# Re-staging the attention score and row-maximum pipeline across head boundaries, with the key projection moved ahead of the query projection for the next head

A Trainium2 kernel in raw Bass, reviewed for correctness before it was run.

## The reference

~~~python
import jax, jax.numpy as jnp
from jax import lax
import numpy as np
D_MODEL = 1024
BATCH = 1
SEQ = 128
DEPTH = 2
DEC_BATCH = 1
DEC_SEQ = 1024
PAST_LEN = 128
GRID_W = 64
EPS = 1e-6
N_BRANCH = 3
FN_WIDTH = D_MODEL // 4
FN_GROUPS = 4
POOL_WINDOWS = (2, 4, 8, 16)
POOL_WIDTH = D_MODEL // 4
POOL_GC = POOL_WIDTH // len(POOL_WINDOWS)
N_HEADS = 8
QK_NOPE = D_MODEL // 16
QK_ROPE = D_MODEL // 32
V_DIM = D_MODEL // 16
Q_RANK = D_MODEL // 4
KV_RANK = D_MODEL // 8
ATT_WIDTH = N_HEADS * V_DIM
ROPE_THETA = 10000.0
Q_BLOCK = 128
IN_SIZES = (FN_WIDTH, FN_WIDTH, POOL_WIDTH, POOL_WIDTH, Q_RANK, KV_RANK, QK_ROPE, ATT_WIDTH, N_BRANCH * D_MODEL)
IN_WIDTH = sum(IN_SIZES)
kernel_name = "hybrid_fourier_pool_mla_diffusion_step"
def _rmsnorm(x, g):
    xf = x.astype(jnp.float32)
    r = lax.rsqrt(jnp.mean(xf * xf, axis=-1, keepdims=True) + EPS)
    return (xf * r).astype(x.dtype) * g
def _split_cols(p):
    parts, off = [], 0
    for s in IN_SIZES:
        parts.append(p[..., off:off + s])
        off += s
    return parts
def _axial_rope(L, dtype):
    rows = L // GRID_W
    t = jnp.arange(L)
    row = jnp.repeat(jnp.arange(rows), GRID_W).astype(jnp.float32)
    col = (t % GRID_W).astype(jnp.float32)
    half = QK_ROPE // 2
    freqs = ROPE_THETA ** (-jnp.arange(0, half, 2, dtype=jnp.float32) / half)
    ar = row[:, None] * freqs
    ac = col[:, None] * freqs
    cos = jnp.concatenate([jnp.cos(ar), jnp.cos(ar), jnp.cos(ac), jnp.cos(ac)], axis=-1)
    sin = jnp.concatenate([jnp.sin(ar), jnp.sin(ar), jnp.sin(ac), jnp.sin(ac)], axis=-1)
    return cos.astype(dtype), sin.astype(dtype)
def _rot_half(x):
    h = x.shape[-1] // 2
    return jnp.concatenate([-x[..., h:], x[..., :h]], axis=-1)
def _apply_rope(x, cos, sin):
    half = QK_ROPE // 2
    rx = jnp.concatenate([_rot_half(x[..., :half]), _rot_half(x[..., half:])], axis=-1)
    return x * cos + rx * sin
def _fourier_mix(u):
    B, L, _ = u.shape
    ug = u.reshape(B, L, FN_GROUPS, FN_WIDTH // FN_GROUPS).astype(jnp.float32)
    f = jnp.fft.fft2(ug, axes=(1, 3), norm="ortho").real
    return f.reshape(B, L, FN_WIDTH).astype(u.dtype)
def _pool_mix(u, pool_w, pool_scale):
    B, L, _ = u.shape
    uf = u.astype(jnp.float32)
    cs = jnp.concatenate([jnp.zeros((B, 1, POOL_WIDTH), jnp.float32), jnp.cumsum(uf, axis=1)], axis=1)
    t = jnp.arange(L)
    outs = []
    for gi, w in enumerate(POOL_WINDOWS):
        left = w // 2
        right = w - 1 - left
        lo = jnp.clip(t - left, 0, L - 1)
        hi = jnp.clip(t + right, 0, L - 1)
        cnt = (hi - lo + 1).astype(jnp.float32)
        csg = cs[..., gi * POOL_GC:(gi + 1) * POOL_GC]
        outs.append((csg[:, hi + 1] - csg[:, lo]) / cnt[None, :, None])
    pooled = (jnp.concatenate(outs, axis=-1) - uf).astype(u.dtype)
    pg = pooled.reshape(B, L, len(POOL_WINDOWS), POOL_GC)
    mixed = jnp.einsum('blgc,gcd->blgd', pg, pool_w).reshape(B, L, POOL_WIDTH)
    return mixed * pool_scale
def _block_attention(q, k, v):
    B, Lq, H, Dq = q.shape
    nb = Lq // Q_BLOCK
    qb = q.reshape(B, nb, Q_BLOCK, H, Dq).transpose(1, 0, 2, 3, 4)
    scale = Dq ** -0.5
    def one(qblk):
        s = jnp.einsum('bqhd,bkhd->bhqk', qblk, k, preferred_element_type=jnp.float32) * scale
        p = jax.nn.softmax(s, axis=-1).astype(v.dtype)
        return jnp.einsum('bhqk,bkhd->bqhd', p, v)
    o = lax.map(one, qb)
    return o.transpose(1, 0, 2, 3, 4).reshape(B, Lq, H, v.shape[-1])
def _layer(h, mod, w, rope, ctx):
    B, L, _ = h.shape
    shift, scale, gate = jnp.split(mod, 3, axis=-1)
    xn = _rmsnorm(h, w['norm_g']) * (1.0 + scale[..., None, :]) + shift[..., None, :]
    a_in, a_z, b_in, b_z, q_lat, kv_lat, k_rope, c_z, g_all = _split_cols(xn @ w['w_in'])
    ya = (_fourier_mix(a_in) * jax.nn.silu(a_z)) @ w['w_br_a']
    yb = (_pool_mix(b_in, w['pool_w'], w['pool_scale']) * jax.nn.silu(b_z)) @ w['w_br_b']
    q = (_rmsnorm(q_lat, w['q_norm_g']) @ w['w_q_up']).reshape(B, L, N_HEADS, QK_NOPE + QK_ROPE)
    q_nope, q_rope = q[..., :QK_NOPE], q[..., QK_NOPE:]
    ckv = _rmsnorm(kv_lat, w['kv_norm_g'])
    if rope is not None:
        cos, sin = rope
        q_rope = _apply_rope(q_rope, cos[:, None, :], sin[:, None, :])
        k_rope_p = _apply_rope(k_rope, cos, sin)
    else:
        k_rope_p = k_rope
    q_full = jnp.concatenate([q_nope, q_rope], axis=-1)
    if ctx is not None:
        ckv_all = jnp.concatenate([ckv, ctx[0]], axis=1)
        kr_all = jnp.concatenate([k_rope_p, ctx[1]], axis=1)
    else:
        ckv_all, kr_all = ckv, k_rope_p
    Lk = ckv_all.shape[1]
    kv = (ckv_all @ w['w_kv_up']).reshape(B, Lk, N_HEADS, QK_NOPE + V_DIM)
    k_nope, v = kv[..., :QK_NOPE], kv[..., QK_NOPE:]
    k = jnp.concatenate([k_nope, jnp.broadcast_to(kr_all[:, :, None, :], (B, Lk, N_HEADS, QK_ROPE))], axis=-1)
    o = _block_attention(q_full, k, v).reshape(B, L, ATT_WIDTH)
    yc = (o * jax.nn.silu(c_z)) @ w['w_br_c']
    g = jax.nn.sigmoid(g_all).reshape(B, L, N_BRANCH, D_MODEL)
    y = g[:, :, 0] * ya + g[:, :, 1] * yb + g[:, :, 2] * yc
    h_new = h + gate[..., None, :] * (y @ w['w_out'])
    return h_new, ckv, k_rope
def setup_inputs(seed: int = 0) -> dict:
    key = jax.random.key(seed)
    ks = jax.random.split(key, 24)
    f32 = jnp.float32
    def nrm(k, shape, s):
        return jax.random.normal(k, shape, f32) * s
    return {
        'x_prompt': nrm(ks[0], (BATCH, SEQ, D_MODEL), 1.0),
        'x_sample': nrm(ks[1], (DEC_BATCH, DEC_SEQ, D_MODEL), 1.0),
        'cache_ckv': nrm(ks[2], (DEC_BATCH, DEPTH, PAST_LEN, KV_RANK), 1.0),
        'cache_krope': nrm(ks[3], (DEC_BATCH, DEPTH, PAST_LEN, QK_ROPE), 1.0),
        'c': nrm(ks[4], (DEC_BATCH, D_MODEL), 1.0),
        'c_ctx': nrm(ks[5], (D_MODEL,), 1.0),
        'norm_g': 1.0 + nrm(ks[6], (DEPTH, D_MODEL), 0.02),
        'w_mod': nrm(ks[7], (DEPTH, D_MODEL, 3 * D_MODEL), 0.5 * D_MODEL ** -0.5),
        'b_mod': nrm(ks[8], (DEPTH, 3 * D_MODEL), 0.01),
        'w_in': nrm(ks[9], (DEPTH, D_MODEL, IN_WIDTH), D_MODEL ** -0.5),
        'pool_w': nrm(ks[10], (DEPTH, len(POOL_WINDOWS), POOL_GC, POOL_GC), POOL_GC ** -0.5),
        'pool_scale': 1.0 + nrm(ks[11], (DEPTH, POOL_WIDTH), 0.02),
        'q_norm_g': 1.0 + nrm(ks[12], (DEPTH, Q_RANK), 0.02),
        'w_q_up': nrm(ks[13], (DEPTH, Q_RANK, N_HEADS * (QK_NOPE + QK_ROPE)), Q_RANK ** -0.5),
        'kv_norm_g': 1.0 + nrm(ks[14], (DEPTH, KV_RANK), 0.02),
        'w_kv_up': nrm(ks[15], (DEPTH, KV_RANK, N_HEADS * (QK_NOPE + V_DIM)), KV_RANK ** -0.5),
        'w_br_a': nrm(ks[16], (DEPTH, FN_WIDTH, D_MODEL), FN_WIDTH ** -0.5),
        'w_br_b': nrm(ks[17], (DEPTH, POOL_WIDTH, D_MODEL), POOL_WIDTH ** -0.5),
        'w_br_c': nrm(ks[18], (DEPTH, ATT_WIDTH, D_MODEL), ATT_WIDTH ** -0.5),
        'w_out': nrm(ks[19], (DEPTH, D_MODEL, D_MODEL), D_MODEL ** -0.5),
        'final_norm_g': 1.0 + nrm(ks[20], (D_MODEL,), 0.02),
    }
def reference(x_prompt, x_sample, cache_ckv, cache_krope, c, c_ctx, norm_g, w_mod, b_mod, w_in, pool_w,
              pool_scale, q_norm_g, w_q_up, kv_norm_g, w_kv_up, w_br_a, w_br_b, w_br_c, w_out, final_norm_g):
    rope = _axial_rope(x_sample.shape[1], x_sample.dtype)
    hp, hs = x_prompt, x_sample
    ckv_list, kr_list = [], []
    for l in range(DEPTH):
        w = {'norm_g': norm_g[l], 'w_in': w_in[l], 'pool_w': pool_w[l], 'pool_scale': pool_scale[l],
             'q_norm_g': q_norm_g[l], 'w_q_up': w_q_up[l], 'kv_norm_g': kv_norm_g[l], 'w_kv_up': w_kv_up[l],
             'w_br_a': w_br_a[l], 'w_br_b': w_br_b[l], 'w_br_c': w_br_c[l], 'w_out': w_out[l]}
        mod_ctx = jax.nn.silu(c_ctx) @ w_mod[l] + b_mod[l]
        mod_lat = jax.nn.silu(c) @ w_mod[l] + b_mod[l]
        hp, ckv_l, kr_l = _layer(hp, mod_ctx, w, None, None)
        ckv_list.append(ckv_l)
        kr_list.append(kr_l)
        hs, _, _ = _layer(hs, mod_lat, w, rope, (cache_ckv[:, l], cache_krope[:, l]))
    y_prompt = _rmsnorm(hp, final_norm_g)
    y_sample = _rmsnorm(hs, final_norm_g)
    new_ckv = jnp.stack(ckv_list, axis=1)
    new_krope = jnp.stack(kr_list, axis=1)
    return (y_prompt, y_sample, new_ckv, new_krope)
_drawn_inputs = setup_inputs
def setup_inputs(seed=0):
    import zlib
    import numpy as np
    out = dict(_drawn_inputs(seed))
    spreads = {}
    factors = {'cache_ckv': 8.0,
     'cache_krope': 8.0,
     'norm_g': 2.944,
     'b_mod': 3.979,
     'pool_scale': 8.0,
     'q_norm_g': 8.0,
     'w_q_up': 2.746,
     'kv_norm_g': 2.918,
     'final_norm_g': 2.947}
    for name, (base, spread) in spreads.items():
        noise = np.random.default_rng([zlib.crc32(name.encode()), seed]).standard_normal(out[name].shape)
        drawn = base * np.exp(spread * noise) if base else spread * noise
        out[name] = __import__('jax').numpy.asarray(drawn.astype(out[name].dtype))
    for name, factor in factors.items():
        out[name] = (out[name] * factor).astype(out[name].dtype)
    return out
~~~

## The kernel before

This version passed the check below.

Parts that the change does not touch are left out, as marked.

~~~python
import numpy as np
from concourse import mybir
from concourse.alu_op_type import AluOpType as ALU
F32 = mybir.dt.float32
F32R = mybir.dt.float32r
ACT = mybir.ActivationFunctionType
AX = mybir.AxisListType
P = 128
D = 1024
DEPTH = 2
SEQ = 128
LAT = 1024
PAST = 128
TOK = LAT + SEQ
TT = TOK // P
KF = D // P
CH = 384
NCH = TOK // CH
CT = CH // P
HEADS = 8
NOPE, ROPE, VDIM = 64, 32, 64
QR, KVR = 256, 128
KEYS = LAT + PAST + SEQ
KS = KEYS // P
EPS = 1e-6
GRID_W = 64
WINDOWS = (2, 4, 8, 16)
COL_AIN, COL_AZ, COL_BIN, COL_BZ, COL_Q, COL_KV, COL_CZ, COL_G = 0, 256, 512, 768, 1024, 1280, 1440, 1952
LATENT = QR + KVR + 32
TOK_UNITS = tuple((COL_AIN + P * i, P) for i in range(2)) + tuple((COL_Q + P * i, min(P, LATENT - P * i)) for i in range(4))
FEAT_COLS = tuple(COL_BIN + P * i for i in range(2)) + tuple(COL_AZ + P * i for i in range(2)) \
    + tuple(COL_BZ + P * i for i in range(2)) + tuple(COL_CZ + P * i for i in range(4))
PAD = 8
SAMPLE0, PROMPT0, POOLW = PAD, PAD + LAT + 2 * PAD, LAT + SEQ + 4 * PAD
KVW = 224
def make_tables():
    n = np.arange(P)
    def cs(r, length, scale):
        ang = 2 * np.pi * ((n[:, None] * (8 * n[None, :] + r)) % length) / length if length == LAT \
            else 2 * np.pi * ((n[:, None] * n[None, :]) % length) / length
        return np.cos(ang) * scale, np.sin(ang) * scale
    big, small = 1 / np.sqrt(LAT * 64.0), 1 / np.sqrt(SEQ * 64.0)
# ... lines 43 to 55 left out
    m = np.arange(64)
    ang = 2 * np.pi * ((m[:, None] * m[None, :]) % 64) / 64
    chan = np.zeros((P, 3, P))
    for g in (0, 64):
# ... lines 60 to 64 left out
    t = np.arange(LAT)
    ar = (t // GRID_W).astype(np.float32)[:, None] * freqs
    ac = (t % GRID_W).astype(np.float32)[:, None] * freqs
    cos = np.concatenate([np.cos(ar), np.cos(ar), np.cos(ac), np.cos(ac)], 1)
    sin = np.concatenate([np.sin(ar), np.sin(ar), np.sin(ac), np.sin(ac)], 1)
    sign = np.tile(np.r_[-np.ones(8), np.ones(8)], 2)
# ... lines 71 to 86 left out
def bank_plan():
# ... lines 88 to 94 left out
    for l in range(DEPTH):
# ... lines 96 to 101 left out
        add(l, "chan", 0, 6, 6)
        add(l, "attn", 6, 2, len(attention_items()))
        add(l, "score", 0, 5, HEADS * (3 * TT - 2))
        add(l, "mixed", 5, 1, HEADS * GROUPS)
        add(l, "gate", 0, 3, 3 * 3 * KF)
# ... lines 107 to 122 left out
GATE_ROWS = 17
BRANCH_TILES = ((0, 2), (2, 4), (4, 8))
LATER = [(0, m) for m in range(16, 24)] + [(l, m) for l in range(1, DEPTH) for m in range(24)]
OUT_COLS = ((0, 256), (256, 640), (640, 1024))
OUT_TILES = ((4, 6), (0, 3), (3, 6))
OUT_DEST = (0, 1, 2, 3, 4, 5, 0, 1)
NORM_IN_OUT = {5: (0, 0, 3), 6: (0, 3, 6), 7: (0, 6, 8)}
NORM_IN_ROWS = {1: 1, 4: 2}
# ... lines 131 to 134 left out
    n0 = later(GATE_ROWS)[0]
    return ("later", n) if n < n0 else ("last", n - n0)
TILES = HEADS * TT
GROUPS = 5
K_CHUNKS = ((0, 512), (512, 768), (768, 1280))
K_PLACES = (0, 512, 0)
def parts(m):
    return 1 if m % TT == 8 else 3
def score_item(m, c):
    h, j = divmod(m, TT)
    return h * (3 * TT - 2) + 3 * j + c
STEPS = TILES + 3
PE_STEP = (("turn", 0), ("score", 0), ("mix", 0), ("turn", 1), ("score", 1), ("mix", 1),
           ("turn", 2), ("score", 2), ("mix", 2))
DVE_STEP = (("beside", 0), ("unmix", 0), ("low", 0), ("sum", 0), ("max", 0), ("low", 1),
            ("max", 1), ("low", 2))
GATE_STEPS = (TILES - TT + 2, TILES - TT + 4)
BESIDE_STEPS = (1, 2, 3, 4, 5, 6)
def mix_slots(s):
    slots = [None, None, None]
    h, j = divmod(s, TT)
    if j in (3, 5, 7) and h < HEADS:
        slots[1], slots[2] = (h, (j - 3) // 2, (0, 1)), (h, (j - 3) // 2, (2, 3, 4))
    if j in (4, 6, 8) and h < HEADS:
        slots = [(h, (j - 4) // 2, (5,)), (h, (j - 4) // 2, (6, 7)), (h, (j - 4) // 2, (8,))]
    if h and j == 0:
        slots[1], slots[2] = (h - 1, 3, (0, 1)), (h - 1, 3, (2, 3, 4))
    if h and j == 1:
        slots = [(h - 1, 3, (5,)), (h - 1, 3, (6, 7)), (h - 1, 3, (8,))]
    if h and j == 2:
        slots[1] = (h - 1, 4, (0,))
    return slots
VALUE_PARTS = ((0, 9), (9, 10))
def new_values(s):
    h, j = divmod(s, TT)
    return (h // 2, j - 1) if h % 2 == 0 and 0 < h < HEADS and j in (1, 2) else None
def turned(m, c):
    if not 0 <= m < TILES:
        return None
    if parts(m) == 3:
        return c
    return 0 if c == 2 else None
def mixed_in(s):
    for slot in mix_slots(s):
        if slot and (slot[2][-1] == 8 or slot[1] == 4):
            return slot[:2]
    return None
def beside(s):
    h, j = divmod(s, TT)
    if j in BESIDE_STEPS and h + 1 < HEADS:
        n = BESIDE_STEPS.index(j)
        return [("qk"[n // 3], h + 1, n % 3)]
    return []
def attention_items():
    order = [(kind, 0, i) for kind in "kq" for i in range(3)]
    for s in range(STEPS):
        if 1 <= s <= TILES:
            order += [("t", s - 1, g) for g in range(parts(s - 1))]
        order += beside(s)
    return {key: n for n, key in enumerate(order)}
def hybrid_step(nc, x_prompt, x_sample, cache_ckv, cache_krope, c, c_ctx, norm_g, w_mod, b_mod, w_in,
                pool_w, pool_scale, q_norm_g, w_q_up, kv_norm_g, w_kv_up, w_br_a, w_br_b, w_br_c,
                w_out, final_norm_g, tab, y_prompt, y_sample, new_ckv, new_krope, park_hi, park_lo, rows_mid):
    plan = bank_plan()
    base = 16512
    class Region:
        def __init__(self, start, size):
            self.at, self.end = start, start + size
        def put(self, name, shape, dt=F32):
            t = nc.alloc_sbuf_tensor_at(name, [P] + shape, dt, offset=self.at)
# ... lines 205 to 227 left out
    XB = r.put("branch_high_ab", [2, TOK], F32R)
# ... lines 229 to 256 left out
    BR = region("br").put("branch", [KF, TOK])
    BS = region("br").put("branch_split", [KF, TOK], F32R)
# ... lines 259 to 266 left out
    XH = r.put("xn_high", [KF, TOK], F32R)
    XL = r.put("xn_low", [KF, TOK], F32R)
    r = region("xy")
    qhatT = r.put("qhatT", [2, TOK], F32R)
    V = r.put("values", [KS, HEADS * VDIM])
# ... lines 272 to 278 left out
    XR = r.put("spectrum", [2, 2, 6, P])
    H = region("r2").put("rows", [TT, D])
    Y = region("r2").put("merged", [KF, TOK])
# ... lines 282 to 288 left out
    PT = r.put("probsT", [2, 2, 9, 2 * P], F32R)
# ... lines 290 to 292 left out
    U = r.put("dft_u", [8, 256])
# ... lines 294 to 322 left out
    PS = nc.alloc_psum_tensor("ps", [P, 8, 512], F32)
    sems = {}
    def S(name):
        if name not in sems:
            sems[name] = nc.alloc_semaphore(name)
# ... lines 328 to 331 left out
    SMALL = 16 * 13
    attn = attention_items()
    def item(l, phase, n):
        first, banks, start = plan[(l, phase)]
# ... lines 336 to 357 left out
    def split_unit(key, srcs, dest, release):
        nonlocal n_split
        unit(key, srcs, n_split, None)
        split_plan.append((unit_at[key], dest, last_in.get(dest)))
        last_in[dest] = release
# ... lines 363 to 365 left out
    for m in range(16):
        unit(("mod", 0, m), [(0, KF, wcols(w_mod, 0, m * P))], None, (0, "mod", m))
    for l in range(DEPTH):
        for u, (c0, width) in enumerate(TOK_UNITS):
# ... lines 370 to 374 left out
        for u in range(3 * KF):
# ... lines 376 to 380 left out
            for n in (later(u) if l == 0 else ()):
                lm, m = LATER[n]
                unit(("later", n), [(0, KF, wcols(w_mod, lm, m * P))], None, (16 * (n + 1),))
        for u in range(8):
            split_unit(("out", l, u), [(0, KF, wcols(w_out, l, u * P))], OUT_DEST[u],
# ... lines 386 to 412 left out
    def turned_place(m, gg, part):
        h, j = divmod(m, TT)
        if j == 8:
            return PTp[:, part:part + 1, :]
# ... lines 417 to 424 left out
    def load_units(sp, lo, hi):
        for n in range(lo, hi):
            srcs = units[n][0]
            if n >= 4:
                _, k, release = units[n - 4]
                if k is not None:
                    sp.wait_ge(S("split_low"), k + 1)
                elif len(release) == 1:
                    sp.wait_ge(S("mod_sum"), release[0])
                else:
# ... lines 435 to 437 left out
    def load_branch(sp, l, u):
        b3, j = divmod(u, KF)
        k0, k1 = BRANCH_TILES[b3]
        sp.dma_start(wbr[:, u % 2, 0:k1 - k0, :], wcols((w_br_a, w_br_b, w_br_c)[b3], l, j * P))\
# ... lines 442 to 450 left out
    Y_PIECES = [(ch, j) for ch in range(NCH) for j in range(KF - 1)] + [(ch, KF - 1) for ch in range(NCH)]
# ... lines 452 to 458 left out
    def _(sp):
# ... lines 460 to 481 left out
        for l in range(DEPTH):
# ... lines 483 to 495 left out
            sp.dma_start(kvk[:, 8, 0:KVR], cache_ckv[0, l]).then_inc(S("small_in"), 16)
            for off in (128, 160, 192):
                sp.dma_start(kvk[:, 8, off:off + ROPE], cache_krope[0, l]).then_inc(S("small_in"), 16)
            if l:
                for dst, src in ((q_scale, "q_scale"), (pool_mat, "vec_zero")):
                    sp.dma_start(dst[:], tab[src]).then_inc(S("const_in"), 16)
            sp.wait_ge(S("const_in"), 48 + 32 * l)
            for g in range(4):
                o = 64 * (g % 2)
                sp.dma_start(pool_mat[o:o + 64, g // 2, o:o + 64], pool_w[l, g]).then_inc(S("small_in"), 16)
            load_units(sp, unit_at[("feat", l, 2)], unit_at[("feat", l, 9)] + 1)
            sp.wait_ge(S("lat_ready"), l + 1)
            sp.dma_start(new_ckv[0, l], kvk[:, 9, 0:KVR]).then_inc(S("stored"), 16)
            sp.dma_start(new_krope[0, l], kvk[:, 9, KVR:KVR + ROPE]).then_inc(S("stored"), 16)
            sp.wait_ge(S("parked"), 16 * 6 * (l + 1))
            filled(sp, l, "feat", 29)
            sp.dma_start(seq_dft[:], tab["seq_dft"]).then_inc(S("dft_in"), 16)
            sp.dma_start(chan_dft[:], tab["chan_dft"]).then_inc(S("dft_in"), 16)
            filled(sp, l, "attn", attn[("k", HEADS - 1, 2)])
            load_units(sp, unit_at[("gate", l, 0)], unit_at[("gate", l, 1)] + 1)
            for u in range(2):
                load_branch(sp, l, u)
            def back(full, parked, k0, k1, name, ch=None):
                sl = slice(0, TOK) if ch is None else slice(ch * CH, (ch + 1) * CH)
                sp.dma_start(full[:, k0:k1, sl].bitcast(F32), parked[:, k0:k1, sl]).then_inc(S(name), 16)
            filled(sp, l, "score", (HEADS - 1) * (3 * TT - 2) - 1)
            sp.wait_ge(S("v_ready"), HEADS * (l + 1))
            back(XH, park_hi, 0, KF, "xn_high_back")
            back(XL, park_lo, 3, 4, "xn_back")
            filled(sp, l, "score", HEADS * (3 * TT - 2) - 1)
            back(XL, park_lo, 0, 3, "xn_back")
            back(XL, park_lo, 4, 6, "xn_back")
            filled(sp, l, "attn", attn[("t", TILES - 2, 2)])
            for ch in range(NCH):
                back(XL, park_lo, 6, KF, f"xn_back{ch}", ch)
            at_unit = unit_at[("gate", l, 1)] + 1
            filled(sp, l, "mixed", HEADS * GROUPS - 1)
            for u in range(2, 3 * KF):
# ... lines 534 to 536 left out
                load_units(sp, at_unit, unit_at[("gate", l, u)] + 1)
                at_unit = max(at_unit, unit_at[("gate", l, u)] + 1)
            filled(sp, l, "branch", 3 * (3 * KF - 3) + 2)
            load_branch(sp, l, 3 * KF - 1)
# ... lines 541 to 564 left out
    def _(act):
# ... lines 566 to 573 left out
        def squares(l, ch, out=xhat):
            if l and out is not xhat:
                act.wait_ge(S("rows_added"), 3 * TT * l)
            if l * NCH + ch:
                act.wait_ge(S("roots"), l * NCH + ch)
            for tt in range(CT):
                t = ch * CT + tt
                if tt and out is not xhat:
                    act.wait_ge(S("squares"), (l * NCH + ch) * CT + tt)
                if l == 0:
# ... lines 584 to 591 left out
        def norm_values(l, ch, f0, f1):
            for f in range(f0, f1):
# ... lines 594 to 597 left out
                if f == 0:
                    act.wait_ge(S("scale_ready"), l + 1)
                parts = cond_parts(ch)
                for i, (cond, c0, c1) in enumerate(parts):
                    ins = a.activation(vtmp[:, n % 3, c0:c1], PS[:, b, c0:c1], ACT.Identity,
                                       bias=modT[:, l % 2, f, cond:cond + 1], scale=scaleT[:, f, cond:cond + 1])
                    if i == len(parts) - 1:
                        ins.then_inc(bank_free[b], 1)
        read_out(act, 0, "vec", 0)
# ... lines 607 to 614 left out
        for l in range(DEPTH):
# ... lines 616 to 689 left out
            def exps(m, c):
                if c == 0:
                    act.wait_ge(S("negmax"), l * TILES + m + 1)
                    if m >= 2:
                        filled(act, l, "attn", attn[("t", m - 2, parts(m - 2) - 1)])
                n = score_item(m, c)
                b = filled(act, l, "score", n)
                w = CH if parts(m) == 3 else P
                a.activation((P0, P1)[m % 2][:, c * CH:c * CH + w], PS[:, b, 0:w], ACT.Exp,
                             bias=negmax[:, m % 2:m % 2 + 1], accum_out=partsum[:, m % 2, c:c + 1])\
                    .then_inc(bank_free[b], 1)
            def turned_high(m, gg):
                h, j = divmod(m, TT)
                b = filled(act, l, "attn", attn[("t", m, gg)])
                if m == 0 and gg == 0:
                    act.wait_ge(S("stored"), 32 * (l + 1))
                if gg == 0:
                    if j < 8 and h * 4 + j // 2 >= 2:
                        hh, gr = divmod(h * 4 + j // 2 - 2, 4)
                        filled(act, l, "mixed", hh * GROUPS + gr)
                    if j == 8 and h:
                        filled(act, l, "mixed", h * GROUPS - 1)
                n = parts(m)
                ins = a.activation(turned_place(m, gg, 0), PS[:, b, 0:n * P].rearrange("p (k c) -> p k c", k=n), ACT.Copy)
                if gg == n - 1:
                    if j < 8 and j % 2 == 0 and h * 4 + j // 2 >= 2:
                        hh, gr = divmod(h * 4 + j // 2 - 2, 4)
                        act.wait_ge(S("gated"), (l * HEADS + hh) * GROUPS + gr + 1)
                    if j == 8 and h:
# ... lines 719 to 721 left out
            def lift(hh, gr):
                G = hh * GROUPS + gr
                w = 2 * P if gr < 4 else P
                b = filled(act, l, "mixed", G)
                if l * HEADS * GROUPS + G:
                    act.wait_ge(S("gated"), l * HEADS * GROUPS + G)
                rows = slice(VDIM * (hh % 2), VDIM * (hh % 2) + VDIM)
                lows = slice(VDIM * (1 - hh % 2), VDIM * (1 - hh % 2) + VDIM)
                a.activation(mixed_out[rows, 0:w], PS[lows, b, 0:w], ACT.Copy).then_inc(S("lifted"), 1)
            def beside_high(kind, h, i):
                if kind == "q":
                    sl = slice(i * CH, (i + 1) * CH)
                    read_out(act, l, "attn", attn[(kind, h, i)])
                    if h >= 2 and i == 0:
                        filled(act, l, "score", (h - 1) * (3 * TT - 2) - 1)
                    a.activation(qT[:, h % 2, 0, sl], qtmp[:, i % 2, :], ACT.Copy).then_inc(S("q_high"), 1)
                elif kind == "k":
                    b = filled(act, l, "attn", attn[(kind, h, i)])
                    c0, c1 = K_CHUNKS[i]
                    o = K_PLACES[i]
                    act.wait_ge(S("q_low"), (l * HEADS + h) * 3 + (3 if h else 0))
                    if i == 2:
                        act.wait_ge(S("k_low"), (l * HEADS + h) * 3 + 1)
                    elif l * HEADS + h:
                        act.wait_ge(S("k_low"), (l * HEADS + h) * 3)
                    a.activation(ktmp[0:NOPE, o:o + c1 - c0], PS[0:NOPE, b, 0:c1 - c0], ACT.Copy).then_inc(bank_free[b], 1)
            def values_high(pair, part):
                k0, k1 = VALUE_PARTS[part]
                if pair:
                    filled(act, l, "mixed", 2 * pair * GROUPS - 2 + part)
                else:
                    for n in (KS - 2, KS - 1):
                        read_out(act, l, "val", n)
                    filled(act, l, "seq", 11)
                a.activation(vh[:, k0:k1, 0:4:3, :], pair_values(pair, k0, k1), ACT.Copy).then_inc(S("v_high"), 1)
            for i in range(3):
                beside_high("k", 0, i)
            values_high(0, 0)
            values_high(0, 1)
            for i in range(3):
                beside_high("q", 0, i)
            for s in range(STEPS):
                if s and mixed_in(s - 1):
                    lift(*mixed_in(s - 1))
                for c in range(3):
                    if turned(s - 1, c) is not None:
                        turned_high(s - 1, turned(s - 1, c))
                    if s < TILES and c < parts(s):
                        exps(s, c)
                    if c == 0 and s:
                        for it in beside(s - 1):
                            if it[0] == "q":
                                beside_high(*it)
                for it in beside(s):
                    if it[0] == "k":
                        beside_high(*it)
                if new_values(s):
                    values_high(*new_values(s))
# ... lines 780 to 784 left out
            def branch_weights_high(u):
                k0, k1 = BRANCH_TILES[u // KF]
                act.wait_ge(S(f"branch_in{u % 2}"), 16 * (l * 3 * KF // 2 + u // 2 + 1))
                a.activation(wbr_high[:, u % 2, 0:k1 - k0, :], wbr[:, u % 2, 0:k1 - k0, :], ACT.Copy)\
                    .then_inc(S("wbr_high"), 1)
            act.wait_ge(S("q_low"), HEADS * 3 * (l + 1))
            branch_tile_high(0)
            branch_tile_high(1)
# ... lines 793 to 849 left out
    def _(pool):
# ... lines 851 to 868 left out
        for l in range(DEPTH):
# ... lines 870 to 908 left out
            def values_low(pair, part):
# ... lines 910 to 913 left out
                g.tensor_tensor(vh[:, k0:k1, 1:3, :], pair_values(pair, k0, k1), vh[:, k0:k1, 0:4:3, :].bitcast(F32),
                                ALU.subtract).then_inc(S("v_ready"), 1)
            def q_low(h, i):
                own_done()
                done["q_low"] += 1
                pool.wait_ge(S("q_high"), (l * HEADS + h) * 3 + i + 1)
                sl = slice(i * CH, (i + 1) * CH)
                g.tensor_tensor(qT[:, h % 2, 1, sl], qtmp[:, i % 2, :], qT[:, h % 2, 0, sl].bitcast(F32), ALU.subtract)\
                    .then_inc(S("q_low"), 1)
            def k_split(h, i):
                own_done()
# ... lines 925 to 931 left out
                g.tensor_tensor(kT[0:NOPE, h % 2, 1, c0:c1], x, kT[0:NOPE, h % 2, 0, c0:c1].bitcast(F32), ALU.subtract)\
                    .then_inc(S("k_low"), 1)
            def gated(hh, gr):
                own_done()
                done["gated"] += 1
                G = hh * GROUPS + gr
# ... lines 938 to 1035 left out
    def _(dve):
# ... lines 1037 to 1078 left out
        def mod_products(n):
            nu = unit_at[("later", n)]
            arrived(dve, nu)
            for k in range(KF):
                for cond in range(2):
                    acc = mod_sums[:, n % 2, cond, :]
                    w = raw[:, nu % 4, k, :]
                    if k == 0:
                        v.tensor_scalar(acc, w, silu_c[:, k, cond:cond + 1], None, ALU.mult).then_inc(S("mod_sum"), 1)
                    else:
                        dve.wait_ge(S("mod_sum"), 16 * n + 2 * k + cond - 1)
# ... lines 1090 to 1111 left out
        for l in range(DEPTH):
# ... lines 1113 to 1218 left out
            for h in range(2):
                dve.wait_ge(S("wq_high"), l * HEADS + h + 1)
                for hi, lo, src in head_columns(h):
                    ins = v.tensor_tensor(lo, src, hi.bitcast(F32), ALU.subtract)
                ins.then_inc(S("wq_ready"), 1)
            for n in range(4):
                b = filled(dve, l, "turn", 10 + n)
                w = min(CH, KEYS - CH * n)
                sl = slice(CH * n, CH * n + w)
                dve.wait_ge(S("kr_high"), 4 * l + n + 1)
                v.tensor_tensor(kT[NOPE:, 0, 1, sl], PS[NOPE:, b, 0:w], kT[NOPE:, 0, 0, sl].bitcast(F32), ALU.subtract)\
                    .then_inc(bank_free[b], 1)
            def query_values(h, i):
                b = filled(dve, l, "attn", attn[("q", h, i)])
                n = (l * HEADS + h) * 3 + i
                if n > 1:
                    dve.wait_ge(S("q_low"), n - 1 if i else n)
                if i == 0:
                    dve.wait_ge(S("k_low"), (l * HEADS + h) * 3 + (0 if h else 3))
                sl = slice(i * CH, (i + 1) * CH)
                v.tensor_tensor(qtmp[:, i % 2, :], PS[:, b, 0:CH], q_scale[:, sl], ALU.mult).then_inc(bank_free[b], 1)
            for n in range(6):
                kt, part = n // 3, n % 3
                b = filled(dve, l, "chan", n)
                z = BR[:, kt, 0:LAT].rearrange("p (m r) -> p r m", r=8)
                pb = PS[:, b, :].rearrange("p (r m) -> p r m", r=4)
                if part == 0:
                    ins = v.tensor_tensor(z[:, 0:4, :], pb, z[:, 0:4, :], ALU.mult)
                elif part == 1:
                    v.tensor_tensor(z[:, 4, :], pb[:, 0, :], z[:, 4, :], ALU.mult)
                    for r3 in range(3):
                        ins = v.tensor_tensor(z[:, 5 + r3, :], pb[:, 1 + r3, ::-1], z[:, 5 + r3, :], ALU.mult)
                else:
                    zp = BR[:, kt, LAT:TOK]
                    ins = v.tensor_tensor(zp, PS[:, b, 0:P], zp, ALU.mult)
                ins.then_inc(bank_free[b], 1)
            for i in range(3):
                query_values(0, i)
            def maxes(m, c):
                b = filled(dve, l, "score", score_item(m, c))
                w = CH if parts(m) == 3 else P
                v.tensor_reduce(partmax[:, m % 2, c:c + 1], PS[:, b, 0:w], AX.X, ALU.max).then_inc(S("partmax"), 1)
            def negmaxes(m):
                dve.wait_ge(S("partmax"), l * HEADS * (3 * TT - 2) + score_item(m, parts(m) - 1) + 1)
                if m >= 2:
                    read_out(dve, l, "score", score_item(m - 2, parts(m - 2) - 1))
                v.tensor_reduce(negmax[:, m % 2:m % 2 + 1], partmax[:, m % 2, 0:parts(m)], AX.X, ALU.max, negate=True)\
                    .then_inc(S("negmax"), 1)
            def turned_low(m, gg):
                b = filled(dve, l, "attn", attn[("t", m, gg)])
                dve.wait_ge(S("pt_high"), l * HEADS * (3 * TT - 2) + score_item(m, gg) + 1)
                n = parts(m)
                v.tensor_tensor(turned_place(m, gg, 1), PS[:, b, 0:n * P].rearrange("p (k c) -> p k c", k=n),
                                turned_place(m, gg, 0).bitcast(F32), ALU.subtract).then_inc(bank_free[b], 1)
            def sum_inverses(m):
                read_out(dve, l, "score", score_item(m, parts(m) - 1))
                g = l * TILES + m
                v.tensor_reduce(rowsum[:, m % 2:m % 2 + 1], partsum[:, m % 2, 0:parts(m)], AX.X, ALU.add)\
                    .then_inc(S("rowsum"), 1)
                dve.wait_ge(S("rowsum"), g + 1)
                if m >= 2:
                    filled(dve, l, "attn", attn[("t", m - 2, parts(m - 2) - 1)])
                v.reciprocal(sum_inv[:, m % 2:m % 2 + 1], rowsum[:, m % 2:m % 2 + 1]).then_inc(S("sum_inv"), 1)
            def unmix(hh, gr):
                G = hh * GROUPS + gr
                g = l * HEADS * GROUPS + G
                w = 2 * P if gr < 4 else P
                b = filled(dve, l, "mixed", G)
                dve.wait_ge(S("lifted"), g + 1)
                rows = slice(VDIM * (hh % 2), VDIM * (hh % 2) + VDIM)
                v.tensor_tensor(mixed_out[rows, 0:w], PS[rows, b, 0:w], mixed_out[rows, 0:w], ALU.add)\
                    .then_inc(bank_free[b], 1)
            maxes(0, 0)
            maxes(0, 1)
            for s in range(STEPS):
                if s < TILES:
                    maxes(s, parts(s) - 1)
                    negmaxes(s)
                for what, c in DVE_STEP:
                    if what == "sum" and 1 <= s <= TILES:
                        sum_inverses(s - 1)
                    if what == "unmix" and s and mixed_in(s - 1):
                        unmix(*mixed_in(s - 1))
                    if what == "beside" and s:
                        for kind, hh, i in beside(s - 1):
                            if kind == "q":
                                query_values(hh, i)
                    if what == "max" and s + 1 < TILES and c < parts(s + 1) - 1:
                        maxes(s + 1, c)
                    if what == "low" and turned(s - 1, c) is not None:
                        turned_low(s - 1, turned(s - 1, c))
            unmix(*mixed_in(STEPS - 1))
            def split_low_beside(key):
                k = split_k[key]
                n, dest, _ = split_plan[k]
                dve.wait_ge(S("split_high"), k + 1)
                dve.wait_ge(S("split_low"), k)
                d = split_dest(dest)
                v.tensor_tensor(d[:, 1], raw_unit(n), d[:, 0].bitcast(F32), ALU.subtract).then_inc(S("split_low"), 1)
            def y_low(ch, j):
                sl = slice(ch * CH, (ch + 1) * CH)
                dve.wait_ge(S("y_high"), l * NCH * KF + Y_PIECES.index((ch, j)) + 1)
                v.tensor_tensor(XL[:, j, sl], Y[:, j, sl], XH[:, j, sl].bitcast(F32), ALU.subtract)\
                    .then_inc(S("y_low"), 1)
            def branch_tile_low(k):
                dve.wait_ge(S("br_high"), KF * l + k + 1)
                v.tensor_tensor(BS[:, k, :], BR[:, k, :], branch_high(k).bitcast(F32), ALU.subtract)\
# ... lines 1326 to 1395 left out
    def _(pe):
# ... lines 1397 to 1434 left out
        for l in range(DEPTH):
# ... lines 1436 to 1497 left out
            for n in range(12):
# ... lines 1499 to 1502 left out
                if r in (0, 4):
                    ins = mm(out, U[:, r // 4, ks], seq_dft[:, 6 + r // 4, :], start=True, stop=True)
                elif r == 5:
                    ins = mm(out, atok[:, 8, ks], seq_dft[:, 8, :], start=True, stop=True)
                else:
# ... lines 1508 to 1511 left out
            def beside_pe(kind, h, i):
                it = attn[(kind, h, i)]
                b = pe_takes(pe, l, "attn", it)
                if kind == "q":
                    if i == 0:
# ... lines 1517 to 1535 left out
            for n in range(6):
                kt, part = n // 3, n % 3
                b = pe_takes(pe, l, "chan", n)
                if part == 0:
                    mm(PS[:, b, :], cd, XR[:, kt, 0, 0:4, :], start=True, stop=False)
                    ins = mm(PS[:, b, :], sd, XR[:, kt, 1, 0:4, :], start=False, stop=True)
                elif part == 1:
                    for q in range(4):
                        out = PS[:, b, q * P:(q + 1) * P]
# ... lines 1545 to 1549 left out
                ins.then_inc(bank_full[b], 1)
            def scores(m, c):
                h, j = divmod(m, TT)
                if j % CT == 0 and c == 0:
                    pe.wait_ge(S("q_low"), (l * HEADS + h) * 3 + j // CT + 1)
                if j == 0 and c == 0:
                    pe.wait_ge(S("k_low"), (l * HEADS + h) * 3 + 3)
                    for n in (range(10, 14) if h == 0 else ()):
                        read_out(pe, l, "turn", n)
# ... lines 1559 to 1562 left out
                ks = slice(9 * P, 10 * P) if j == 8 else slice(c * CH, (c + 1) * CH)
                b = pe_takes(pe, l, "score", score_item(m, c))
                three_pass(PS[:, b, 0:P if j == 8 else CH], qT[:, u, 0, qs], qT[:, u, 1, qs], kT[:, u, 0, ks],
                           kT[:, u, 1, ks], True, True).then_inc(bank_full[b], 1)
            def turn(m, gg):
                read_out(pe, l, "score", score_item(m, gg))
                b = pe_takes(pe, l, "attn", attn[("t", m, gg)])
                for q in range(parts(m)):
                    ins = nc.tensor.transpose(PS[:, b, q * P:(q + 1) * P],
                                              (P0, P1)[m % 2][:, (3 * gg + q) * P:(3 * gg + q + 1) * P], ident[:])
                if gg == parts(m) - 1:
                    pe.wait_ge(S("sum_inv"), l * TILES + m + 1)
                    ins = nc.tensor.transpose(PS[:, b, CH:CH + P], sum_inv[:, m % 2:m % 2 + 1].broadcast_to([P, P]), ident[:])
                ins.then_inc(bank_full[b], 1)
            def mix(hh, gr, kts):
                G = hh * GROUPS + gr
# ... lines 1579 to 1584 left out
                for kt in kts:
                    if kt % 3 == 0:
                        for j in ((2 * gr, 2 * gr + 1) if gr < 4 else (8,)):
                            read_out(pe, l, "attn", attn[("t", hh * TT + j, kt // 3)])
                    if gr < 4:
                        sl, xh, xl = kt, PT[:, gr % 2, 0, kt, :], PT[:, gr % 2, 1, kt, :]
                    else:
                        sl, xh, xl = 9, PTp[:, 0, :], PTp[:, 1, :]
                    last = kt == 8 or gr == 4
                    vhl = vh[:, sl, 2 * (hh % 2):2 * (hh % 2) + 2, :].rearrange("p a v -> p (a v)")
                    mm(PS[:, b, 0:w], vhl, xh, start=(kt == 0 or gr == 4), stop=False)
                    ins = mm(PS[:, b, 0:w], vhl, xl, start=False, stop=last)
                if last:
# ... lines 1598 to 1600 left out
            for c in range(3):
                scores(0, c)
            def gate_high(ch):
                if ch == 0:
                    pe.wait_ge(S("split_low"), split_k[("gate", l, 0)] + 1)
                    pe.wait_ge(S("xn_high_back"), 16 * (l + 1))
                b = pe_takes(pe, l, "gate", ch)
                for part in range(2):
                    for k in range(KF):
                        mm(PS[:, b, 0:CH], bs[:, 4, part, k, :], XH[:, k, ch * CH:(ch + 1) * CH],
                           start=(part == 0 and k == 0), stop=False)
            def gate_low(ch):
                b = item(l, "gate", ch)[0]
                for k in range(KF):
                    ins = mm(PS[:, b, 0:CH], bs[:, 4, 0, k, :], XL[:, k, ch * CH:(ch + 1) * CH], start=False,
                             stop=(k == KF - 1))
                ins.then_inc(bank_full[b], 1)
            for s in range(STEPS):
                if s > TILES:
                    gate_high(s - TILES)
                for what, c in PE_STEP:
                    if s == TILES and (what, c) == ("mix", 1):
                        gate_high(0)
                    if what == "score" and s + 1 < TILES and c < parts(s + 1):
                        scores(s + 1, c)
                    if what == "turn" and turned(s - 1, c) is not None:
                        turn(s - 1, turned(s - 1, c))
                    if what == "mix" and mix_slots(s)[c]:
                        mix(*mix_slots(s)[c])
                for it in beside(s):
                    beside_pe(*it)
            def gate_rows(n):
                cond, hf = n // 2, n % 2
                if n == 0:
                    pe.wait_ge(S("mod_ready"), 8 if l == 0 else len(LATER))
                b = pe_takes(pe, l, "gbc", n)
                for q in range(4):
                    f = 16 + 4 * hf + q
                    ins = nc.tensor.transpose(PS[:, b, q * P:(q + 1) * P],
                                              modT[:, l % 2, f, cond:cond + 1].broadcast_to([P, P]), ident[:])
                ins.then_inc(bank_full[b], 1)
            for u in range(3 * KF):
                for n in (later(u - 1) if l == 0 and u else ()):
# ... lines 1644 to 1668 left out
            for p in range(3):
                pe.wait_ge(S("split_low"), split_k[("out", l, (1, 4, 7)[p])] + 1)
                w = bs[:, OUT_TILES[p][0]:OUT_TILES[p][1]]
                for t in range(TT):
# ... lines 1673 to 1680 left out
                    if l + 1 < DEPTH and p == 2 and t in NORM_IN_OUT:
                        norm_turn(l + 1, *NORM_IN_OUT[t])
    block_cm.__exit__(None, None, None)
_INS = ["x_prompt", "x_sample", "cache_ckv", "cache_krope", "c", "c_ctx", "norm_g", "w_mod", "b_mod", "w_in",
        "pool_w", "pool_scale", "q_norm_g", "w_q_up", "kv_norm_g", "w_kv_up", "w_br_a", "w_br_b", "w_br_c",
        "w_out", "final_norm_g"]
_OUTS = [(1, SEQ, D), (1, LAT, D), (1, DEPTH, SEQ, KVR), (1, DEPTH, SEQ, ROPE)]
def kernel(**inputs):
# ... lines 1689 to 1694 left out
    for name in _INS:
        a = _np.ascontiguousarray(inputs[name])
        arrays[f"in_{name}"] = a
        args.append(nc.dram_tensor(f"in_{name}", a.shape, _mybir.dt.from_np(a.dtype), kind="ExternalInput").ap())
    for name, a in make_tables().items():
        a = _np.ascontiguousarray(a, dtype=_np.float32)
        arrays[f"tab_{name}"] = a
        tab[name] = nc.dram_tensor(f"tab_{name}", a.shape, _mybir.dt.float32, kind="ExternalInput").ap()
    outs = [nc.dram_tensor(f"out_{i}", s, _mybir.dt.float32, kind="ExternalOutput").ap() for i, s in enumerate(_OUTS)]
    park = [nc.dram_tensor(n, s, _mybir.dt.float32).ap()
# ... lines 1705 to 1709 left out
~~~

## The change

Each head ends in a one-part prompt tile, so the step around it leaves the tensor engine with less score work than the other steps. The change fills that gap by issuing the next head's first score parts beside the short tile, through `score_slot`, and gives the vector engine a matching order of row maxima through `max_slots`. So that the next head's keys are ready that early, `beside` now makes keys in steps 1 to 3 and queries in steps 4 to 6. The waits that guard the shared staging buffer and the gate loads are turned round to match.

~~~diff
--- before.py
+++ after.py
@@ -149,8 +149,25 @@
 DVE_STEP = (("beside", 0), ("unmix", 0), ("low", 0), ("sum", 0), ("max", 0), ("low", 1),
             ("max", 1), ("low", 2))
 GATE_STEPS = (TILES - TT + 2, TILES - TT + 4)
 BESIDE_STEPS = (1, 2, 3, 4, 5, 6)
+def score_slot(s, c):
+    h, j = divmod(s, TT)
+    if j < TT - 2:
+        return s + 1, c
+    m = (h + 1) * TT
+    slots = [(m - 1, 0), (m, 0), (m, 1)] if j == TT - 2 else [(m, 2), None, None]
+    return slots[c] if slots[c] and slots[c][0] < TILES else None
+def max_slots(s):
+    h, j = divmod(s, TT)
+    m = (h + 1) * TT
+    if j == TT - 2:
+        slots = [None, (m - 1, 0), (m, 0)]
+    elif j == TT - 1:
+        slots = [None, (m, 1), (m, 2)]
+    else:
+        slots = [(s, 2) if j or not s else None, (s + 1, 0), (s + 1, 1)]
+    return [it if it and it[0] < TILES else None for it in slots]
 def mix_slots(s):
     slots = [None, None, None]
     h, j = divmod(s, TT)
     if j in (3, 5, 7) and h < HEADS:
@@ -182,9 +199,9 @@
 def beside(s):
     h, j = divmod(s, TT)
     if j in BESIDE_STEPS and h + 1 < HEADS:
         n = BESIDE_STEPS.index(j)
-        return [("qk"[n // 3], h + 1, n % 3)]
+        return [("kq"[n // 3], h + 1, n % 3)]
     return []
 def attention_items():
     order = [(kind, 0, i) for kind in "kq" for i in range(3)]
     for s in range(STEPS):
@@ -510,9 +527,9 @@
             sp.wait_ge(S("parked"), 16 * 6 * (l + 1))
             filled(sp, l, "feat", 29)
             sp.dma_start(seq_dft[:], tab["seq_dft"]).then_inc(S("dft_in"), 16)
             sp.dma_start(chan_dft[:], tab["chan_dft"]).then_inc(S("dft_in"), 16)
-            filled(sp, l, "attn", attn[("k", HEADS - 1, 2)])
+            filled(sp, l, "attn", attn[("q", HEADS - 1, 2)])
             load_units(sp, unit_at[("gate", l, 0)], unit_at[("gate", l, 1)] + 1)
             for u in range(2):
                 load_branch(sp, l, u)
             def back(full, parked, k0, k1, name, ch=None):
@@ -738,9 +755,9 @@
                 elif kind == "k":
                     b = filled(act, l, "attn", attn[(kind, h, i)])
                     c0, c1 = K_CHUNKS[i]
                     o = K_PLACES[i]
-                    act.wait_ge(S("q_low"), (l * HEADS + h) * 3 + (3 if h else 0))
+                    act.wait_ge(S("q_low"), (l * HEADS + h) * 3)
                     if i == 2:
                         act.wait_ge(S("k_low"), (l * HEADS + h) * 3 + 1)
                     elif l * HEADS + h:
                         act.wait_ge(S("k_low"), (l * HEADS + h) * 3)
@@ -1233,9 +1250,9 @@
                 n = (l * HEADS + h) * 3 + i
                 if n > 1:
                     dve.wait_ge(S("q_low"), n - 1 if i else n)
                 if i == 0:
-                    dve.wait_ge(S("k_low"), (l * HEADS + h) * 3 + (0 if h else 3))
+                    dve.wait_ge(S("k_low"), (l * HEADS + h) * 3 + 3)
                 sl = slice(i * CH, (i + 1) * CH)
                 v.tensor_tensor(qtmp[:, i % 2, :], PS[:, b, 0:CH], q_scale[:, sl], ALU.mult).then_inc(bank_free[b], 1)
             for n in range(6):
                 kt, part = n // 3, n % 3
@@ -1290,10 +1307,11 @@
                     .then_inc(bank_free[b], 1)
             maxes(0, 0)
             maxes(0, 1)
             for s in range(STEPS):
+                if max_slots(s)[0]:
+                    maxes(*max_slots(s)[0])
                 if s < TILES:
-                    maxes(s, parts(s) - 1)
                     negmaxes(s)
                 for what, c in DVE_STEP:
                     if what == "sum" and 1 <= s <= TILES:
                         sum_inverses(s - 1)
@@ -1302,10 +1320,10 @@
                     if what == "beside" and s:
                         for kind, hh, i in beside(s - 1):
                             if kind == "q":
                                 query_values(hh, i)
-                    if what == "max" and s + 1 < TILES and c < parts(s + 1) - 1:
-                        maxes(s + 1, c)
+                    if what == "max" and max_slots(s)[1 + c]:
+                        maxes(*max_slots(s)[1 + c])
                     if what == "low" and turned(s - 1, c) is not None:
                         turned_low(s - 1, turned(s - 1, c))
             unmix(*mixed_in(STEPS - 1))
             def split_low_beside(key):
@@ -1620,10 +1638,10 @@
                     gate_high(s - TILES)
                 for what, c in PE_STEP:
                     if s == TILES and (what, c) == ("mix", 1):
                         gate_high(0)
-                    if what == "score" and s + 1 < TILES and c < parts(s + 1):
-                        scores(s + 1, c)
+                    if what == "score" and score_slot(s, c):
+                        scores(*score_slot(s, c))
                     if what == "turn" and turned(s - 1, c) is not None:
                         turn(s - 1, turned(s - 1, c))
                     if what == "mix" and mix_slots(s)[c]:
                         mix(*mix_slots(s)[c])
~~~

## The check

The check is the build for the chip, then a run in the instruction-level simulator with its race detector on. The run must end, and the outputs must be finite and agree with the reference within bounds. The ways it can end:

A. it passes
B. a data race: two accesses to the same memory (SBUF, PSUM or DRAM) that nothing orders, a PSUM bank conflict among them
C. a semaphore race: a wait that different increments can meet, or an increment or clear that is not ordered with a wait and can change what the wait sees
D. deadlock or hang: instructions wait on each other for ever, whether the build finds the cycle, the simulator stops, or the run times out
E. NaN or inf turns up in an output or on the way
F. wrong values: finite, but they differ from the reference by more than the check allows
G. a read of memory that was never written or still holds another tile's data, or an access out of bounds
H. the build refuses the kernel: no space, an operand or instruction that the hardware rules do not allow, or a check of the builder such as low-precision accumulation
I. the chip stops the program with an error

## The review, before the run

Constants: `TT` = 9, `TILES` = 72, `STEPS` = 75. Each head has 25 score items. Tiles j = 0..7 have three parts and tile j = 8 has one.

**Staging buffer, key before query.** `beside_high("k")` now waits `q_low` ≥ (l·8+h)·3, which means all earlier heads' queries are split. `query_values` with i = 0 waits `k_low` ≥ (l·8+h)·3+3, which means all three key chunks of this head are split. Head 0 already used this order. No cycle is visible.

**Attention banks.** `attention_items` derives its numbering from `beside`, and the PE emits turns and then `beside(s)` in the same order. Safe.

**kT and qT slots.** The key matmuls for head h+1 start at j = 1, after the PE has issued every score of head h-1, which used the same slot. A split that follows the filled key bank therefore follows those reads. `q_high` keeps its own wait on scores. Safe, though part of `k_split` is not shown.

**SP gate loads.** The wait moves to `("q", HEADS - 1, 2)`, which is now the last beside item. Consistent.

**PE score order, s < 72.** Steps j = 0..6 issue tile s+1. Step j = 7 issues (8,0), (9,0), (9,1), and step j = 8 issues (9,2). In head 0 these are items 24, 25, 26 and 27, so the numbering stays in sequence.

**DVE row maxima: least trusted.** The old loop ran `maxes(s, parts(s) - 1)` at the top of every step, so step 7 ran `maxes(7, 2)`. For the new loop, head 0 gives:
- before the loop: (0,0), (0,1), a count of 2;
- s = 0..6, from `[(s, 2) ..., (s + 1, 0), (s + 1, 1)]`: three each, a count of 23, ending with (6,2), (7,0), (7,1);
- s = 7, from `slots = [None, (m - 1, 0), (m, 0)]`: nothing before `negmaxes`.

No slot anywhere yields (7,2). Step 6 covers only parts 0 and 1 of tile 7, and step 7 has `None` where part 2 belongs. The PE does compute that item (number 23, at step 6).

`negmaxes(7)` then waits `partmax` ≥ `score_item(7, 2) + 1` = 24 in layer 0, while `partmax` stands at 23. Among the lines shown only `maxes` raises this semaphore, and it runs on the DVE itself, behind the wait. The DVE stops for good at step 7 of head 0, layer 0.

The stall spreads. ACT's `exps(7, 0)` waits `negmax` ≥ 8 and has 7. The PE's turn of tile 7 needs that exponential read-out. Score item 26 needs the bank of item 21, which is (7,0), freed by the same exponential. Nothing can break this. The Trainium skill's "Debugging Trainium Hangs" page names an unsatisfiable semaphore wait as a usual cause of such a hang.

**PE tail: a second fault.** `if j < TT - 2: return s + 1, c` dropped the old test `s + 1 < TILES`; only the other branch and `max_slots` filter by `TILES`. At s = 72, 73, 74, j is 0, 1, 2, so the PE issues scores for tiles 73, 74 and 75, items 203 to 211 of a phase planned for 200.

For `scores(75, 0)`, h = 8 and j = 3. In layer 0 it waits `q_low` ≥ 8·3+1+1 = 26, but layer 0 raises it only to 24. Even with the missing maximum restored, the PE would stick at or before that point. The extra fills would also upset the `bank_full` counts.

**Races before the stall.** Up to step 7 the score banks are still taken in order and freed by `exps`, whose `negmax` wait follows every maximum. No unordered access appears there. Numerics and shapes are unchanged. The out-of-range score items could trip a build assertion in the part of `item` not shown, but none is visible.

Chances: A 1%, B 3%, C 1%, D 91%, E 0.5%, F 1%, G 0.5%, H 2%, I 0%.

Forecast: D

## The result

The version deadlocked.

~~~text
DeadlockException: Deadlock detected!
simulate(): machine quiescent with 12 timeline(s) still parked — deadlock:
  core 0 I-1199: parked on SemWait { wait: SyncWait { sync_type: semaphore, id: 170, ant_name: Some("negmax"), wait_mode: sem_ge_imm, wait_value: Some(8), wait_reg: None }, receive_overhead_ns: 4 }
  core 0 I-16734: parked on DeviceAcquire { device: Engine { engine: PE, component: WAIT_STAGE }, role: OTHER, parts: DeviceParts { mask: 65535, mode: 0 } }
  core 0 I-16734: parked on SemWait { wait: SyncWait { sync_type: semaphore, id: 115, ant_name: Some("bank_free7"), wait_mode: sem_ge_imm, wait_value: Some(41), wait_reg: None }, receive_overhead_ns: 29 }
  core 0 I-16735: parked on DeviceAcquire { device: Engine { engine: PE, component: WAIT_STAGE }, role: OTHER, parts: DeviceParts { mask: 65535, mode: 0 } }
  core 0 I-16736: parked on DeviceAcquire { device: Engine { engine: PE, component: WAIT_STAGE }, role: OTHER, parts: DeviceParts { mask: 65535, mode: 0 } }
  core 0 I-16739: parked on DeviceAcquire { device: Engine { engine: PE, component: WAIT_STAGE }, role: OTHER, parts: DeviceParts { mask: 65535, mode: 0 } }
  core 0 I-247: parked on SemWait { wait: SyncWait { sync_type: semaphore, id: 107, ant_name: Some("bank_full7"), wait_mode: sem_ge_imm, wait_value: Some(134), wait_reg: None }, receive_overhead_ns: 0 }
  core 0 I-5296: parked on SemWait { wait: SyncWait { sync_type: semaphore, id: 113, ant_name: Some("bank_free5"), wait_mode: sem_ge_imm, wait_value: Some(12), wait_reg: None }, receive_overhead_ns: 35 }
  core 0 I-5302: parked on DeviceAcquire { device: Engine { engine: Pool, component: WAIT_STAGE }, role: OTHER, parts: DeviceParts { mask: 65535, mode: 0 } }
  core 0 I-9025: parked on SemWait { wait: SyncWait { sync_type: semaphore, id: 193, ant_name: Some("partmax"), wait_mode: sem_ge_imm, wait_value: Some(24), wait_reg: None }, receive_overhead_ns: 11 }
  Core 0: DVE waits for an instruction of its own.
  Core 0: DVE is stuck at I-9025 (EventSemaphore, just before kernel.py:1282): partmax (Sem193) is 23 and must be >= 24. DVE I-9042 (TensorReduce, kernel.py:1277) would add 1, but comes 11 instructions after this wait, on the same engine; 360 more instructions would add to it.
  Core 0: PE is stuck at I-16734 (Matmult, kernel.py:1589): bank_free7 (Sem115) is 40 and must be >= 41. ACT I-1434 (Activation, kernel.py:764) would add 1, but comes 130 instructions after I-1199, where ACT is stuck; 279 more instructions would add to it.
[cut]
~~~

## The repair

A later version passed the same check. Against the failing version:

~~~diff
--- before.py
+++ after.py
@@ -147,27 +147,27 @@
 PE_STEP = (("turn", 0), ("score", 0), ("mix", 0), ("turn", 1), ("score", 1), ("mix", 1),
            ("turn", 2), ("score", 2), ("mix", 2))
 DVE_STEP = (("beside", 0), ("unmix", 0), ("low", 0), ("sum", 0), ("max", 0), ("low", 1),
             ("max", 1), ("low", 2))
 GATE_STEPS = (TILES - TT + 2, TILES - TT + 4)
 BESIDE_STEPS = (1, 2, 3, 4, 5, 6)
 def score_slot(s, c):
     h, j = divmod(s, TT)
     if j < TT - 2:
-        return s + 1, c
+        return (s + 1, c) if s + 1 < TILES else None
     m = (h + 1) * TT
     slots = [(m - 1, 0), (m, 0), (m, 1)] if j == TT - 2 else [(m, 2), None, None]
     return slots[c] if slots[c] and slots[c][0] < TILES else None
 def max_slots(s):
     h, j = divmod(s, TT)
     m = (h + 1) * TT
     if j == TT - 2:
-        slots = [None, (m - 1, 0), (m, 0)]
+        slots = [(s, 2), (m - 1, 0), (m, 0)]
     elif j == TT - 1:
         slots = [None, (m, 1), (m, 2)]
     else:
         slots = [(s, 2) if j or not s else None, (s + 1, 0), (s + 1, 1)]
     return [it if it and it[0] < TILES else None for it in slots]
 def mix_slots(s):
     slots = [None, None, None]
     h, j = divmod(s, TT)
     if j in (3, 5, 7) and h < HEADS:
~~~

## Which parts matter

Each of these was run through the same check:

- only the part of the repair at lines 156 to 156 (from `return s + 1, c`) of the failing version: deadlocked, as before
- only the part of the repair at lines 164 to 164 (from `slots = [None, (m - 1, 0), (m, 0)]`) of the failing version: failed with a data race ("RaceCondition: Single-core race (core 0) / READ(kT_93) without proper synchronization with prior op WRITE(xn_high_89) that updates xn_high_back to 16, but this READ only waited on xn_high_back >= 0. The prior op is SDMA packets on HWDGE queue of SP (qSPDynamicHW) engines 0,1,2,3,4,5,6,7,8,9,10,11,12,13,14,15 (#78 on engine 0). / Prior Instruction I-255 :  SP DMACopy wait:S[v_ready]>=8 out=[dt.float32@xn_high_89_set:[[9216, 128], [1, 9216]]] in=[dt.float32@park_high_set:[[9216, 128], [1, 9216]]] queue=qSPDynamicHW mode=Copy oob_is_err=True cce_op=AluOpTyp")

## Why

**The fault.** The deadlock comes from `slots = [None, (m - 1, 0), (m, 0)]` in `max_slots`. The old DVE loop opened every step below `TILES` with `maxes(s, parts(s) - 1)`, so part 2 of tile 7 was reduced at the top of step 7. The new loop reduces only what `max_slots` lists. Step 6 lists (6,2), (7,0) and (7,1), and step 7 starts with `None`. No trip lists (7,2).

**The count, layer 0.** Two maxima run before the loop. Steps 0 to 6 add three each, so `partmax` reaches 23. At step 7 `negmaxes(7)` waits for `score_item(7, 2) + 1`, which is 3·7 + 2 + 1 = 24. The tool prints the same pair: "partmax (Sem193) is 23 and must be >= 24".

**Order on the DVE.** The waiter is the wait in `negmaxes(7)`. In code order the next `partmax` increment is `maxes(8, 0)`, from the `("max", 0)` slot of the same step. It stands behind the wait on the same in-order engine, hence "DVE waits for an instruction of its own".

**How the stall spreads.**
- ACT's `exps(7, 0)` waits for `negmax` ≥ 8, the printed I-1199. The eighth increment belongs to `negmaxes(7)`.
- The PE's printed line is the transpose in `turn`, waiting on `bank_free7`. `attention_items` numbers ("q", 1, 2) as 29 and ("t", 6, 1) as 31. If items two apart share a bank, as two attention banks suggest, the PE is at `turn(6, 1)` in step 7. Its bank is then freed by `query_values(1, 2)`, which follows `negmaxes(7)` on the DVE. The bank mapping itself is in lines left out. The tool names a later ACT copy as one instruction that would raise the count.

**The repair.** Writing `(s, 2)` in that slot restores the missing maximum before `negmaxes`. It cures this deadlock: PE already computes item 23 in step 6, and with line 164 alone the run failed on a data race instead.

Line 156 changes nothing before step 72, and alone it deadlocked as before, so it has no part in the reported failure. It removes a second fault that the deadlock hid. `return s + 1, c` lost the old bound `s + 1 < TILES`, so steps 72 to 74 issue scores of tiles 73 to 75.

With line 164 alone the run failed on a race: a read of `kT` against the SP load of `XH`, having waited only for `xn_high_back >= 0`. SP starts `back(XH, ...)` once item 174, the last score of head 6, is filled and `v_ready` has reached 8. In step 72 `scores(73, 0)` and `scores(73, 1)` precede `gate_high(0)`, which holds the shown PE wait on `xn_high_back`. Both belong to a head 8 that does not exist. If `u` is `h % 2`, as in `k_split`, they read `kT` slot 0, which head 6 used last.

Both lines are needed to pass. The swap to `"kq"`, the changed `q_low` and `k_low` waits and the moved SP wait remain in the passing version, so neither failure needed a change to them.

**Not settled.** The placement of `kT` and `XH` is in lines left out; only the race message shows that they overlap. Whether the extra scores would also have hung at `scores(75, 0)`, where `q_low` ≥ 26 meets 24 in layer 0, is not run.

## On a chip

The kernel would hang on a chip too: by the code no instruction ahead of the DVE's wait can raise `partmax` from 23 to 24. The Trainium skill's "Debugging Trainium Hangs" lists unsatisfiable semaphore waits among the causes of kernel-level hangs. No chip run is shown.

## The review in hindsight

The review named the cause and chose the right letter. The deciding step was listing what `max_slots` yields trip by trip: "Step 6 covers only parts 0 and 1 of tile 7, and step 7 has `None` where part 2 belongs." Setting 23 against 24 then gave the tool's exact numbers, and `negmax` 7 against 8 gave ACT's stall.

It also found the lost `TILES` bound in `score_slot`, which the runs confirm as a separate fault. There its prediction was incomplete. It wrote that "the PE would stick at or before that point", meaning `scores(75, 0)` in step 74. With line 164 alone the checker reported a race, and the reads that can match its message come in step 72. The review looked at waits and bank counts but did not ask what the extra scores read. The SP line `back(XH, park_hi, 0, KF, "xn_high_back")`, released after the last score of head 6, hinted that memory was being reused; the overlap itself is in left-out lines.

Its account of the PE's stall was also not the first one. It named the turn of tile 7 and score item 26. The printed stall is a transpose waiting for `bank_free7`, which by the count of attention items is `turn(6, 1)`, earlier in PE order.

## What to carry to other kernels

When a fixed loop body is replaced by a schedule function, list every item issued, before the loop and by the function over all trips, and compare the list with the full set: each item once, none missing, none beyond the end. Check the trips where branches meet, because a part that one branch left to the next step can be dropped there, and check that every return path keeps the old bound. For each cumulative wait, count the increments that can happen without it; where only the waiting engine raises the semaphore, those are the ones before the wait in code order. After finding a deadlock, keep reading, since it can hide a second fault such as a race in the drain steps.
